# A change to a kernel

A Trainium2 kernel in raw Bass. Each change is traced through the code before it is run; then its result is given, and at the end why.

## The inputs

From the reference program:

~~~python
D_MODEL = 1024
BATCH = 1
SEQ = 256
DEPTH = 2
HEAD_DIM = 64
N_SB_HEADS = 12
SB_WIDTH = N_SB_HEADS * HEAD_DIM
N_MEM_HEADS = 4
MEM_WIDTH = N_MEM_HEADS * HEAD_DIM
MEM_TOKENS = 256
MIX_WIDTH = SB_WIDTH + MEM_WIDTH
POOL_WINDOWS = (2, 4, 8, 16)
N_POOL_GROUPS = len(POOL_WINDOWS)
POOL_WIDTH = SB_WIDTH
POOL_GROUP = POOL_WIDTH // N_POOL_GROUPS
D_FF = -(-8 * D_MODEL // (3 * 256)) * 256
SB_BLOCK = 128
N_A_LAYERS = DEPTH // 2
N_B_LAYERS = DEPTH - N_A_LAYERS
EPS = 1e-6
DEPTH_2 = 1
PLE_DIM = 256
RMS_EPS = 1e-6
A_HEAD_DIM = 64
A_HEADS = D_MODEL // 128
A_WIDTH = A_HEADS * A_HEAD_DIM
MOBA_BLOCK = 256
MOBA_TOPK = 3
Q_CHUNK = 16
REL_BUCKETS = 32
REL_MAX_EXACT = REL_BUCKETS // 2
REL_MAX_DIST = 128
B_HEAD_DIM = 64
B_HEADS = D_MODEL // 128
B_WIDTH = B_HEADS * B_HEAD_DIM
DECAY_RANK = 64
ICLR_RANK = 64
GN_EPS = 64e-5
A_COLS = 4 * A_WIDTH
RW_COLS = 4 * B_WIDTH + DECAY_RANK + ICLR_RANK
IN_COLS = A_COLS + RW_COLS + 2 * D_MODEL
_drawn_inputs = setup_inputs
def setup_inputs(seed=0):
    out = dict(first_inputs(seed))
    for name, value in second_inputs(seed + 1).items():
        if name != "x":
            out[name + "_2"] = value
    return out
def setup_inputs(seed=0):
    import zlib
    import numpy as np
    out = dict(_drawn_inputs(seed))
    spreads = {}
    factors = {'mem_norm': 8.0,
     'b_norm_mix': 6.059,
     'k_k_2': 13.474,
     'ln_x_b_2': 4.283,
     'kv_norm': 3.185,
     'b_norm_ffn': 4.811}
    for name, (base, spread) in spreads.items():
        noise = np.random.default_rng([zlib.crc32(name.encode()), seed]).standard_normal(out[name].shape)
        drawn = base * np.exp(spread * noise) if base else spread * noise
        out[name] = __import__('jax').numpy.asarray(drawn.astype(out[name].dtype))
    for name, factor in factors.items():
        out[name] = (out[name] * factor).astype(out[name].dtype)
    return out
~~~

## The kernel

This version passes the check below. Parts that the changes do not touch are left out, as marked.

~~~python
from contextlib import ExitStack
import numpy as np
import concourse.bass as bass
from concourse import mybir
from concourse.alu_op_type import AluOpType as ALU
ACT = mybir.ActivationFunctionType
F32 = mybir.dt.float32
F32R = mybir.dt.float32r
AX_X = mybir.AxisListType.X
P = 128
D = 1024
T = 256
KD = D // P
HALF = 64
NSB = 12
# ... lines 16 to 18 left out
EPS = 1e-6
# ... lines 20 to 32 left out
N_DN = 2 * KD
# ... lines 34 to 51 left out
U_OUT2 = U_PB + 2
U_EUP = U_OUT2 + 4
U_EGATE = U_EUP + 1
# ... lines 55 to 60 stand in the diff
    g = u
    for u0 in (U_DNA, U_DNB):
        g -= max(0, min(u - u0, N_DN)) - max(0, min(u - u0, N_DN)) // 2
    g += 3 * max(0, min(u - U_EUP, 1)) + max(0, min(u - U_PA, 4))
    return g
# ... lines 66 to 73 left out
N_VEC = _at
# ... lines 75 to 98 left out
def program(nc, io, out):
    ctx = ExitStack()
    with ctx:
        def sem(name):
            return ctx.enter_context(nc.semaphore(name))
# ... lines 104 to 113 left out
        vec = sb("vec", [P, N_VEC])
        gfp = sb("gfp", [P, KD])
        fnsq = sb("fnsq", [P, KD])
        RS = sb("RS", [P, 2, T])
        RSC = sb("RSC", [P, 2, 2])
        RV = sb("RV", [P, T + 2])
        ACC = sb("ACC", [P, 2, T])
        SQT = sb("SQT", [P, 2, T])
        ident = sb("ident", [P, P])
        ones = sb("ones", [P, P])
# ... lines 124 to 145 left out
        GU = sb("GU", [P, 2, 2, T], F32, block1)
# ... lines 147 to 154 left out
        SA = sb("SA", [P, 6, PADW], F32, layer_a)
        SB = sb("SB", [P, 6, PADW], F32, layer_a)
# ... lines 157 to 174 left out
        C = sb("C", [P, 17, T + 1], F32, block2)
        AI = sb("AI", [P, 4, T], F32, block2)
        KK = sb("KK", [P, 4, T], F32, block2)
        BON = sb("BON", [P, 4, T], F32, block2)
        SGT = sb("SGT", [P, 16, T], F32, block2)
# ... lines 180 to 227 left out
        front = ctx.enter_context(nc.psum_tensor("ps01", [P, 2, 512], F32))
        ps = [front[:, 0, :], front[:, 1, :]]
        ps += [ctx.enter_context(nc.psum_tensor(f"ps{i}", [P, 512], F32)) for i in range(2, 6)]
        both = ctx.enter_context(nc.psum_tensor("ps67", [P, 2, 512], F32))
        ps += [both[:, 0, :], both[:, 1, :]]
        PROJ, STAT, LOG, TRA, OUTP = ps[0:2], ps[2], ps[3:5], ps[5], ps[6:8]
# ... lines 234 to 238 left out
        unit_done = sem("unit_done")
        evac_done = sem("evac_done")
# ... lines 241 to 248 left out
        sq_done, stat_done, rv_done, rs_done = sem("sq_done"), sem("stat_done"), sem("rv_done"), sem("rs_done")
# ... lines 250 to 278 left out
        state_done, inverse_done, gn_sq, gn_rv, gn_rs = (sem("state_done"), sem("inverse_done"), sem("gn_sq"),
                                                         sem("gn_rv"), sem("gn_rs"))
# ... lines 281 to 286 stand in the diff
        table = nc.dram_tensor("bias_table", (8, 2 * T), F32).ap()
        block = ctx.enter_context(nc.Block())
        def need(eng, semaphore, count):
            if not isinstance(count, int) or count > 0:
                eng.wait_ge(semaphore, count)
# ... lines 292 to 301 left out
        def width(u):
            return DN_TILES * P if U_DNA <= u < U_DNA + N_DN or U_DNB <= u < U_DNB + N_DN else UNIT
# ... lines 304 to 325 left out
        for h in range(NSB):
            ahead = h % 2 == 1 and h + 1 < NSB
# ... lines 328 to 470 left out
        def _(pe):
# ... lines 472 to 474 left out
            def bank_free(g):
                if not isinstance(g, int) or g >= 2:
                    pe.wait_ge(evac_done, g - 1)
# ... lines 478 to 503 left out
            def tokens(u, s, g, gp, rh, rl, k0=0, between=None):
# ... lines 505 to 519 left out
                last.then_inc(unit_done, 1)
# ... lines 521 to 530 left out
            def stats_both():
                pe.wait_ge(sq_done, 32)
                pe.wait_ge(rv_done, 5)
# ... lines 534 to 537 left out
                last.then_inc(stat_done, 1)
            def stats(n, cols):
                if n == 6:
                    pe.wait_ge(plain_done, 1)
                    pe.wait_ge(rv_done, 6)
                    nc.tensor.matmul(STAT[:, 0:T], ones[:, :], ACC[:, 0, :], start=True, stop=True,
                                     skip_group_check=True).then_inc(stat_done, 1)
                    return
                need(pe, rv_done, n)
                if n < 2:
                    pe.wait_ge(sums_done, n + 1)
                    last = nc.tensor.matmul(STAT[:, 0:T], ones[:, :], ACC[:, n, :], start=True, stop=True,
                                            skip_group_check=True)
                    if n == 0:
                        for i in range(2):
                            last = nc.tensor.matmul(STAT[:, T + i:T + i + 1], ACC[:, 0, i * P:(i + 1) * P], ones[:, 0:1],
# ... lines 554 to 567 stand in the diff
                            last = nc.tensor.matmul(STAT[:, T + i:T + i + 1], ACC[:, b, i * P:(i + 1) * P], ones[:, 0:1],
                                                    start=False, stop=(b == 1), skip_group_check=True)
                last.then_inc(stat_done, 1)
            def simple(rh, rl, k0, ready, kind=channels):
                def unit(u):
                    g = first_group(u)
# ... lines 574 to 578 left out
            def unit_mv(u):
# ... lines 580 to 594 left out
            def half(u, n):
                g = first_group(u)
                if n == 0:
                    bank_free(g)
                dst = PROJ[g % 2][:, n * T:(n + 1) * T]
                if u in V_UNITS:
                    for k in range(KD):
                        if n == 0 and k % 4 == 0:
                            half_ready(u, k // 4)
                        xh, xl = (r[:, k, n * P:(n + 1) * P] for r in (XH, XL))
                        wh, wl = (w[:, u % 4, k * T:(k + 1) * T] for w in (hi, lo))
                        nc.tensor.matmul(dst, xh, wh, start=(n == 0 and k == 0), stop=False, skip_group_check=True)
                        nc.tensor.matmul(dst, xh, wl, start=False, stop=False, skip_group_check=True)
                        last = nc.tensor.matmul(dst, xl, wh, start=False, stop=(k == KD - 1), skip_group_check=True)
                else:
                    half_ready(u, n)
                    for k in range(KD):
                        c = slice((n * KD + k) * P, (n * KD + k + 1) * P)
                        last = product(dst, hi[:, u % 4, c], lo[:, u % 4, c], HH[:, 8 + k, :], HL[:, 8 + k, :],
                                       n == 0 and k == 0, k == KD - 1)
                if n == 1:
                    last.then_inc(unit_done, 1)
            def out_part(j, m, n0, n1):
# ... lines 618 to 630 left out
                if m == 1 and n1 == 8:
                    last.then_inc(unit_done, 1)
            def gu(u0):
                layer = 0 if u0 == U_GUA else 1
                g0 = first_group(u0)
                ready = from_x(8 + 16 * layer)
                def unit(u, s):
# ... lines 638 to 646 left out
                    last.then_inc(unit_done, 1)
                unit(u0, u0 % 4)
                stats(2 + 2 * layer, False)
                over_units(pe, u0 + 1, N_GU - 1, unit)
# ... lines 651 to 665 stand in the diff
                        if k == 0:
                            half_ready(u, 0)
                        if k == 6:
                            half_ready(u, 1)
                        c = slice(k * P, (k + 1) * P)
                        t = h * DN_TILES + k
                        last = wide_product(DOWN[turn], hi[:, s, c], lo[:, s, c], H2[:, :, t, :],
                                            h == 0 and k == 0, h == 1 and k == DN_TILES - 1)
# ... lines 674 to 683 stand in the diff
                layer, h = divmod(g, 4)
                q = HALF * (h % 2)
                return (QM[q:q + HALF, h // 2, :], MK[q:q + HALF, layer, h // 2, :],
                        lambda sj: MV[:, layer, sj, h * HALF:(h + 1) * HALF], q)
            def logits(g):
                if g % 2:
                    return
                pe.wait_ge(evac_done, first_group(U_IN) + 1)
# ... lines 692 to 694 left out
                for i in range(2):
                    for n in (g, g + 1):
                        Q, K, _, _ = operands(n)
# ... lines 698 to 700 left out
            def turn(g):
# ... lines 702 to 720 left out
            def grouped(b):
# ... lines 722 to 724 left out
                src = {0: SA, 1: SB, 2: SA, 3: SB}
# ... lines 726 to 748 left out
            def blogits(g):
# ... lines 750 to 755 left out
                for i in range(2):
                    for n in both:
                        Q, K, _, _ = operands(n)
# ... lines 759 to 778 left out
            def sbz(h):
# ... lines 780 to 786 left out
                for own in (True, False):
                    for n in (h, h + 1):
                        q = HALF * (n % 2)
                        Q, K = QT[q:q + HALF, n // 2, :], KT[q:q + HALF, n // 2, :]
                        if own:
                            nc.tensor.matmul(z_bank(n)[:, 0:P], K[:, P:T], Q[:, P:T], start=True, stop=False,
                                             skip_group_check=True)
                        else:
                            nc.tensor.matmul(z_bank(n)[:, P:3 * P], K[:, 0:P], Q, start=False, stop=False,
                                             skip_group_check=True)
                for n in (h, h + 1):
                    nc.tensor.matmul(z_bank(n)[:, 0:2 * P], unit[:, :], notbefore[:, :], start=False, stop=False,
                                     skip_group_check=True).then_inc(sb_z, 1)
# ... lines 800 to 822 left out
            def keep_busy(n):
                for _ in range(n):
                    nc.tensor.matmul(STAT[:, 0:P], ones[:, :], ones[:, :], start=True, stop=True, skip_group_check=True)
# ... lines 826 to 1084 left out
            def chunks(g):
# ... lines 1086 to 1098 left out
                for ctl in range(2):
                    for hh in range(2):
                        even, odd = rows_of(0), rows_of(1)
# ... lines 1102 to 1133 left out
            def state(g):
# ... lines 1135 to 1147 left out
            def yt(g):
# ... lines 1149 to 1165 left out
            def gn(g):
# ... lines 1167 to 1171 left out
            def gn2(g):
                pe.wait_ge(gn_sq, g + 1)
                token_sums(GN, YQ, 2)
            def gn3(g):
                pe.wait_ge(gn_rs, g + 1)
                to_channels((GN,))
            def pair_of(u0, groups, ready):
                for k0, k1 in groups:
                    for u in (u0, u0 + 1):
                        g = first_group(u)
                        for m in range(2):
# ... lines 1183 to 1186 left out
                            for k in range(k0, k1):
                                ready(k)
                                c = slice((m * KD + k) * P, (m * KD + k + 1) * P)
                                last = product(PROJ[g % 2][:, m * T:(m + 1) * T], hi[:, u % 4, c], lo[:, u % 4, c],
                                               XH[:, k, :], XL[:, k, :], m == 0 and k == 0, k == KD - 1)
                        if k1 == KD:
# ... lines 1193 to 1198 stand in the diff
                    pe.wait_ge(ph_ready, 2)
                half_ready(U_EUP, j // 2)
                rows(U_EUP, first_group(U_EUP) + j, 4 * j, 2, PH, PL).then_inc(part_done if j < 3 else unit_done, 1)
            def unit_pb(u):
                g = first_group(u)
# ... lines 1204 to 1211 left out
                last.then_inc(unit_done, 1)
            def unit_out2(u):
                if u > U_OUT2 + 1:
# ... lines 1215 to 1222 stand in the diff
                elif u == U_EGATE + 3:
                    g = first_group(u)
                    bank_free(g)
                    for m in range(2):
# ... lines 1227 to 1231 left out
                        last.then_inc(half_out if m == 0 else unit_done, 1)
            run({
# ... lines 1234 to 1243 left out
                "logits": logits, "turn": turn, "pv": pv, "grouped": grouped,
                "half": half, "out_part": out_part, "blogits": blogits, "bturn": bturn, "bpv": bpv, "sbz": sbz, "sbcum": sbcum, "sbpv": sbpv,
# ... lines 1246 to 1252 stand in the diff
            def split_hi(u, s, n):
                h = n // 2 if n == UNIT else 6 * P
                if isinstance(u, int) and u == 1:
                    act.wait_ge(one_in, 16)
                elif isinstance(u, int):
# ... lines 1258 to 1268 left out
            def loop_units(u0, n, body):
                if n >= 8:
                    with act.Fori(0, n // 4) as i:
                        for j in range(4):
                            ahead = u0 + j + AHEAD
# ... lines 1274 to 1282 left out
            def ahead(u):
                if U_OUTA <= u < N_UNITS - AHEAD:
                    split_hi(u + AHEAD, (u + AHEAD) % 4, width(u + AHEAD))
# ... lines 1286 to 1288 left out
            def rstd(n, cols):
                act.wait_ge(rv_done, n + 1)
                last = nc.scalar.activation(RS[:, n % 2, :], RV[:, 0:T], ACT.Sqrt)
                if cols:
                    last = nc.scalar.activation(RSC[:, n % 2, :], RV[:, T:T + 2], ACT.Sqrt)
                last.then_inc(rs_done, 1)
            act.dma_start(vec[:, :], io["vec"]).then_inc(vecs_in, 16)
            def mem_in_():
# ... lines 1297 to 1301 left out
                def tiles(k0, k1):
                    for k in range(k0, k1):
                        split_tile(HH[:, 8 + k, :], MEM[:, k, :], vec[:, VEC["mem_norm"] + k:VEC["mem_norm"] + k + 1], eh_ready)
# ... lines 1305 to 1318 left out
            def mem_sum():
                nc.scalar.activation(SQ8[:, 0:4, :], MEM[:, 0:4, :], ACT.Square).then_inc(squared, 1)
            def x_square():
                act.wait_ge(sums_done, 1)
                nc.scalar.activation(SQ8[:, :, :], X[:, :, :], ACT.Square).then_inc(squared, 1)
            def unit_mv(u):
# ... lines 1325 to 1349 left out
            def gu(u0):
                layer = 0 if u0 == U_GUA else 1
                m0 = N_GU * layer
                def lower_terms(u, s):
                    act.wait_ge(unit_done, u + 1)
# ... lines 1355 to 1360 left out
                def hidden(u, s):
# ... lines 1362 to 1367 left out
                    src = GU[:, g, 1, :] if isinstance(m, int) else GU[:, g, 1:2, :]
                    nc.scalar.activation(dst, src, ACT.Copy).then_inc(hh_ready, 1)
# ... lines 1370 to 1374 left out
                for u in range(u0 + N_GU - 5, u0 + N_GU):
                    step(u, u % 4, width(u + AHEAD))
            def down(u0):
                layer = 0 if u0 == U_DNA else 1
# ... lines 1379 to 1385 stand in the diff
                        else:
                            dst, src, gain = (a[:, bass.ds(m, 1)] if a is gains else a[:, bass.ds(m, 1), :]
                                              for a in (XH, X, gains))
# ... lines 1389 to 1402 stand in the diff
                for k in range(4 * part, 4 * part + 4):
                    split_tile(HH[:, 8 + k, :], X[:, k, :], vec[:, c + k:c + k + 1], eh_ready)
            def soft(g):
                act.wait_ge(att_max, g + 1)
                need(act, att_turned, g - 1)
# ... lines 1408 to 1417 left out
            def turn(g):
# ... lines 1419 to 1427 left out
            def grouped(b):
                act.wait_ge(grouped_done, b + 1)
                bank = (LOG[0], LOG[1], OUTP[0])[b]
                for t in (2 * b, 2 * b + 1):
                    c = VEC["a_scale"] + t
                    nc.scalar.activation(HH[:, t, :], bank[:, (t % 2) * T:(t % 2 + 1) * T], ACT.Copy,
                                         scale=vec[:, c:c + 1]).then_inc(mh_ready, 1)
# ... lines 1435 to 1440 left out
            def half(u, n):
                h = UNIT // 2
                v = u + AHEAD
                if n == 0:
                    act.wait_ge(loaded[v % 4], arrived(v))
                nc.scalar.activation(hi[:, v % 4, n * h:(n + 1) * h], raw[:, v % 4, n * h:(n + 1) * h],
                                     ACT.Copy).then_inc(hi_ready, 1)
# ... lines 1448 to 1491 left out
            def split_half(u, half):
                if u < N_UNITS:
                    h = UNIT // 2
                    if half == 0:
                        act.wait_ge(loaded[u % 4], 16 * (u // 4 + 1))
                    nc.scalar.activation(hi[:, u % 4, half * h:(half + 1) * h], raw[:, u % 4, half * h:(half + 1) * h],
                                         ACT.Copy).then_inc(hi_ready, 1)
# ... lines 1499 to 1598 left out
            def tok(g, kind):
# ... lines 1600 to 1604 left out
                else:
                    src = ps[b][:, :].rearrange("p (q h c) -> p h q c", q=4, h=2)
# ... lines 1607 to 1631 left out
            def yt(g):
# ... lines 1633 to 1637 left out
            def gn(g):
                skip(GN)
            def gn2(g):
                skip(GN)
                act.wait_ge(gn_rv, g + 1)
                nc.scalar.activation(NR[:, 0:8], NR[:, 0:8], ACT.Sqrt).then_inc(gn_rs, 1)
            def gn3(g):
# ... lines 1645 to 1649 left out
            def unit_pb(u):
# ... lines 1651 to 1660 left out
                    split_tile(PH[:, k, :], PIN[:, k, :], None, ph_ready)
            def out2_first():
                ahead(U_OUT2)
# ... lines 1664 to 1674 stand in the diff
                    act.wait_ge(part_done, 5 + j)
                else:
                    act.wait_ge(unit_done, U_EUP + 1)
# ... lines 1678 to 1685 stand in the diff
                    split_tile(XH[:, m, :], X[:, m, :], None, xh_ready)
                    if m == 0:
                        eup(3)
                    if m in (3, 5):
                        split_half(U_EGATE + 2, (m - 3) // 2)
                nc.scalar.preload_act_table_set("sigmoid_and_others")
            def unit_egate(u):
# ... lines 1693 to 1697 left out
                if j < 3:
                    act.wait_ge(unit_done, u + 1)
# ... lines 1700 to 1702 left out
                for m in range(2):
                    if m == 0:
                        act.wait_ge(half_out, 1)
                    else:
                        act.wait_ge(unit_done, u + 1)
                    nc.scalar.activation(SIG[:, j % 2, m, :], ps[(g % 2, ST)[m]][:, m * T:(m + 1) * T],
                                         ACT.Sigmoid).then_inc(sig_done, 1)
            run({
                "rw_first": rw_first, "unit_rw": ahead, "unit_lr": ahead, "low": low, "kk": kk, "kk_norm": kk_norm,
                "bonus": bonus, "exps": exps, "z_silu": z_silu, "fill": fill, "fill_split": fill_split, "gate_sig": gate_sig,
                "mlog": mlog, "madd": madd, "mturn": mturn, "mpv": mpv, "tok": tok, "grams": grams, "lv": lv,
                "level_y": level_y, "level_n": level_n, "apply": apply, "chunks": chunks, "sa": sa, "yt": yt,
                "gn": gn, "gn2": gn2, "gn3": gn3, "gn4": gn4, "unit_pb": unit_pb, "unit_out2": unit_out2, "eup": lambda j: eup(j) if j < 3 else None, "out2_first": out2_first, "shift": shift, "tanh": tanh, "keys_in": keys_in, "mix_in": mix_in,
# ... lines 1716 to 1722 stand in the diff
                "half": half, "out_part": out_part, "blogits": bsoft, "bturn": bturn, "bpv": bpv, "sblog": sblog, "sbexp": sbexp, "sbpv": sbpv, "log_table": log_table,
            })
        @block.vector
        def _(dve):
            chain = [0]
            def link(ins):
                chain[0] += 1
                ins.then_inc(dve_chain, 1)
                dve.wait_ge(dve_chain, chain[0])
# ... lines 1732 to 1737 left out
            def ahead(u):
                if U_OUTA <= u < N_UNITS - AHEAD:
                    split_lo(u + AHEAD, (u + AHEAD) % 4, width(u + AHEAD))
# ... lines 1741 to 1747 left out
            def rstd(n, cols, eps=EPS):
                w = T + 2 if cols else T
                dve.wait_ge(stat_done, n + 1)
                need(dve, rs_done, n)
                link(nc.vector.tensor_scalar(RV[:, 0:w], STAT[:, 0:w], 1.0 / D, eps, ALU.mult, ALU.add))
                nc.vector.reciprocal(RV[:, 0:w], RV[:, 0:w]).then_inc(rv_done, 1)
            def scaled(u, dst, n, factor=None, then=True):
                dve.wait_ge(unit_done, u + 1)
                dve.wait_ge(rs_done, n + 1)
                src = bank_of(u).rearrange("p (a b) -> p a b", a=2)
# ... lines 1758 to 1764 left out
            def mem_in_():
# ... lines 1766 to 1770 left out
                def tiles(k0, k1):
                    for k in range(k0, k1):
                        dve.wait_ge(eh_ready, k + 1)
                        c = VEC["mem_norm"] + k
                        lower(HL[:, 8 + k, :], MEM[:, k, :], vec[:, c:c + 1], HH[:, 8 + k, :]).then_inc(el_ready, 1)
# ... lines 1776 to 1831 left out
            def pool(j):
# ... lines 1833 to 1835 left out
                def add(dst, src, by, t0, t1):
# ... lines 1837 to 1863 left out
            def unit_out(u):
# ... lines 1865 to 1870 left out
                src = bank_of(u).rearrange("p (a b) -> p a b", a=2)
# ... lines 1872 to 1886 left out
            def gu(u0):
                layer = 0 if u0 == U_GUA else 1
                m0 = N_GU * layer
                g0 = first_group(u0)
                if layer == 0:
                    dve.wait_ge(table_stored, 16)
                def hidden_in(u, s):
                    dve.wait_ge(lower_in, u + (1 + m0 - u0))
                    banks = GATE_UP[(s - u0) % 2]
                    nc.vector.tensor_tensor(GU[:, s % 2, :, :], GU[:, s % 2, :, :], banks[:, :, 0:T],
                                            ALU.add).then_inc(evac_done, 1)
                    dve.wait_ge(evac_done, u + (g0 - u0 + 1))
# ... lines 1899 to 1917 left out
                dve.wait_ge(rs_done, 3 + 2 * layer)
# ... lines 1919 to 1923 left out
            def down(u0):
                layer = 0 if u0 == U_DNA else 1
                g0 = first_group(u0)
                c = VEC["kv_norm"]
                gains = vec[:, c:c + KD] if layer == 0 else gfp[:, :]
                def tile(a, m):
# ... lines 1930 to 1940 stand in the diff
                        dve.wait_ge(x_part, m + (8 * layer + 1))
                        nc.vector.tensor_tensor(tile(X, m), tile(X, m), lower_, ALU.add).then_inc(x_done, 1)
                        dve.wait_ge(x_done, count)
                        dve.sem_inc(evac_done, 1)
                    late = isinstance(m, int) and m == KD - 1
                    if n and not late:
                        split_lo(u + AHEAD, (s + AHEAD) % 4, n)
                    if odd:
                        dve.wait_ge(xh_ready, m + (16 + 16 * layer + 1))
                        nc.vector.scalar_tensor_tensor(tile(XL, m), tile(X, m), tile(gains, m), tile(XH, m).bitcast(F32),
# ... lines 1951 to 1962 stand in the diff
                    rstd(3, True)
                scaled(u, KT[:, 2 * j:2 * j + 2, :], 3)
# ... lines 1965 to 1970 left out
            def esplit(part):
                c = VEC["b_norm_mix"]
                for k in range(4 * part, 4 * part + 4):
                    dve.wait_ge(eh_ready, 8 + k + 1)
                    lower(HL[:, 8 + k, :], X[:, k, :], vec[:, c + k:c + k + 1], HH[:, 8 + k, :]).then_inc(el_ready, 1)
# ... lines 1976 to 1980 left out
            def soft(g):
                dve.wait_ge(att_exp, g + 1)
                if g < 4:
                    nc.vector.reciprocal(RC[:, g % 2, :], SM[:, g % 2, :]).then_inc(rc_done, 1)
# ... lines 1985 to 1989 left out
            def pv(g):
                if g % 2:
                    t = SBT + (g % 4) // 2
                    count = {1: 1, 3: 8, 5: 15, 7: 16}[g]
                    dve.wait_ge(mh_ready, count)
# ... lines 1995 to 1997 left out
            def half(u, n):
                if n == 1 and u == Q_UNITS[0]:
                    evict_q(u)
                split_half(u + AHEAD, n)
                if n == 1 and u in V_UNITS:
                    evict_v(u)
                elif n == 1 and u != Q_UNITS[0]:
                    evict_q(u)
# ... lines 2006 to 2071 left out
            def take(u, dst, factor=None):
                dve.wait_ge(unit_done, u + 1)
                if factor is None:
                    ins = nc.vector.tensor_tensor(dst, halves(bank_of(u)), twice(RS[:, 1, :]), ALU.mult)
                else:
                    ins = nc.vector.scalar_tensor_tensor(dst, halves(bank_of(u)), factor, twice(RS[:, 1, :]), ALU.mult, ALU.mult)
# ... lines 2078 to 2083 left out
            def split_half(u, half):
                if u < N_UNITS:
                    h = UNIT // 2
                    part = slice(half * h, (half + 1) * h)
                    dve.wait_ge(hi_ready, u * 2 + 1 + half)
                    nc.vector.tensor_tensor(lo[:, u % 4, part], raw[:, u % 4, part], hi[:, u % 4, part].bitcast(F32),
                                            ALU.subtract).then_inc(lo_ready, 1)
# ... lines 2091 to 2306 left out
            def yt(g):
                skip(NB, NA)
            def gn(g):
# ... lines 2310 to 2314 left out
            def gn2(g):
# ... lines 2316 to 2319 left out
            def gn3(g):
# ... lines 2321 to 2336 left out
            def unit_pb(u):
                g = first_group(u)
                for half in range(2):
# ... lines 2340 to 2342 left out
                    else:
                        dve.wait_ge(unit_done, u + 1)
                    dve.wait_ge(gates_done, 8)
                    a, b = SGT[:, 2 * j:2 * j + 2, :], SGT[:, 8 + 2 * j:10 + 2 * j, :]
                    nc.vector.tensor_tensor(b, halves(PROJ[(g + half) % 2][:, :]), b, ALU.mult).then_inc(evac_done, 1)
                    dve.wait_ge(evac_done, g + half + 1)
                    nc.vector.tensor_tensor(a, a, b, ALU.add).then_inc(merged, 1)
                    split_half(u + AHEAD, half)
                    dve.wait_ge(merged, j + 1)
                    for m in (2 * j, 2 * j + 1):
                        dve.wait_ge(xh_ready, 40 + m + 1)
                        lower(XL[:, m, :], SGT[:, m, :], None, XH[:, m, :]).then_inc(xl_ready, 1)
            def out2_first():
                ahead(U_OUT2)
                ahead(U_OUT2 + 1)
# ... lines 2358 to 2384 stand in the diff
            def unit_egate(u):
                j = u - U_EGATE
                dve.wait_ge(evac_done, first_group(u))
                for m0, m1 in ((0, 2),) if j < 3 else ((0, 1), (1, 2)):
                    s = SIG[:, j % 2, m0:m1, :]
                    dve.wait_ge(sig_done, 2 * j + m1)
                    if m1 == 2:
                        dve.sem_inc(evac_done, 1)
                    link(nc.vector.tensor_tensor(s, s, E[:, 2 * j + m0:2 * j + m1, :], ALU.mult))
                    x = X[:, 2 * j + m0:2 * j + m1, :]
                    nc.vector.tensor_tensor(x, x, s, ALU.add).then_inc(out_ready, m1 - m0)
                if j == 0:
                    ahead(U_EGATE + 1)
            run({
# ... lines 2399 to 2412 stand in the diff
                "logits": logits, "soft": soft, "pv": pv, "half": half, "out_part": out_part, "blogits": blogits, "bnorm": bnorm, "bpv": bpv, "sblog": sblog, "sbpv": sbpv,
            })
        @block.gpsimd
        def _(pool):
            chain = [0]
            def link(ins):
                chain[0] += 1
                ins.then_inc(pool_chain, 1)
                pool.wait_ge(pool_chain, chain[0])
# ... lines 2422 to 2435 left out
            def mem_sum():
# ... lines 2437 to 2475 left out
            def residual(n, base):
                def tiles(*_):
                    for m in range(KD):
                        pool.wait_ge(x_done, base + m + 1)
                        squares(n, m, X[:, m, :])
# ... lines 2481 to 2493 left out
            def bias(h):
# ... lines 2495 to 2498 left out
                for i in range(2):
                    src = bass.AP(table.tensor, h * 2 * T + i * P, [[1, P], [1, T]])
# ... lines 2501 to 2508 left out
            def out2(u):
                if u == U_OUT2 + 3:
                    pool.wait_ge(stat_done, 7)
                    base = 32
                    for m in range(6):
                        pool.wait_ge(y_sq, m // 2 + 1)
                        a, q = ACC[:, m % 2, :], SGT[:, m, :]
                        if m < 2:
                            nc.gpsimd.tensor_copy(a, q).then_inc(sq_done, 1)
                        else:
                            pool.wait_ge(sq_done, base + m)
                            nc.gpsimd.tensor_tensor(a, a, q, ALU.add).then_inc(sq_done, 1)
# ... lines 2521 to 2529 left out
def tiles(w):
    k, m = w.shape
    return w.reshape(k // P, P, m // P, P).transpose(0, 2, 1, 3)
# ... lines 2533 to 2535 left out
def token_units(w):
    t = tiles(w)
    k, m = t.shape[:2]
    return t.reshape(k, m // 2, 2, P, P).transpose(1, 3, 0, 2, 4).reshape(-1, P, UNIT)
def ffn_units(w):
# ... lines 2541 to 2548 stand in the diff
    return np.ascontiguousarray(x.reshape(T, -1, P).transpose(2, 1, 0))
def layout(i):
# ... lines 2551 to 2596 left out
~~~

## The check

Each version is built for the chip and then run in the instruction-level simulator with its race detector on. The run must end, and the outputs must be finite and agree with the reference within bounds. A version can fail by a data race, a semaphore race, a deadlock, NaN or inf, wrong values, a read of memory that it has not written, or a refusal by the build. The simulator fills memory that was never written with NaN and refuses most reads of bytes that still belong to an earlier tile.

## Change 1, to the kernel above

~~~diff
--- before.py
+++ after.py
@@ -55,6 +55,8 @@
 N_UNITS = U_EGATE + 4
 UNIT = 16 * P
 DN_TILES = KF // 2
+DN_FIRST = [(0, 0), (1, 0), (0, 1), (1, 1)]
+DN_REST = [(m, h) for m in range(2, KD) for h in range(2)]
 SLOTS = 4
 AHEAD = 2
 def first_group(u):
@@ -281,6 +283,7 @@
         part_done, rest_done, mixed_in, key_mix = sem("part_done"), sem("rest_done"), sem("mixed_in"), sem("key_mix")
         y_sq, sum_taken, half_out = sem("y_sq"), sem("sum_taken"), sem("half_out")
         kk_done, rn_done, scan_done, s_ready = sem("kk_done"), sem("rn_done"), sem("scan_done"), sem("s_ready")
+        root_in = sem("root_in")
         yb_done, ybh_ready, ybl_ready, merged = sem("yb_done"), sem("ybh_ready"), sem("ybl_ready"), sem("merged")
         y_done, p_in, ph_ready, pl_ready, sig_done, out_ready = (sem("y_done"), sem("p_in"), sem("ph_ready"),
                                                                  sem("pl_ready"), sem("sig_done"), sem("out_ready"))
@@ -554,14 +557,19 @@
                                                     start=False, stop=True, skip_group_check=True)
                     last.then_inc(stat_done, 1)
                     return
-                pe.wait_ge(sq_done, 8 * (n - 1) if n < 6 else 8 * (n - 2) - 2)
+                if n == 7:
+                    pe.wait_ge(sq_done, 8 * (n - 2) - 2)
+                    for q, tile in enumerate((ACC[:, 0, :], ACC[:, 1, :], SGT[:, 6, :], SGT[:, 7, :])):
+                        if q == 2:
+                            pe.wait_ge(y_sq, 4)
+                        for i in range(2):
+                            last = nc.tensor.matmul(STAT[:, T + i:T + i + 1], tile[:, i * P:(i + 1) * P], ones[:, 0:1],
+                                                    start=(q == 0 and i == 0), stop=(q == 3), skip_group_check=True)
+                    last.then_inc(stat_done, 1)
+                    return
+                pe.wait_ge(sq_done, 8 * (n - 1))
                 nc.tensor.matmul(STAT[:, 0:T], ones[:, :], ACC[:, 0, :], start=True, stop=False, skip_group_check=True)
                 last = nc.tensor.matmul(STAT[:, 0:T], ones[:, :], ACC[:, 1, :], start=False, stop=True, skip_group_check=True)
-                if n == 7:
-                    pe.wait_ge(y_sq, 4)
-                    for m in (6, 7):
-                        last = nc.tensor.matmul(STAT[:, 0:T], ones[:, :], SGT[:, m, :], start=False, stop=(m == 7),
-                                                skip_group_check=True)
                 if cols:
                     for i in range(2):
                         for b in range(2):
@@ -651,15 +659,12 @@
             def down(u0):
                 layer = 0 if u0 == U_DNA else 1
                 g0 = first_group(u0)
-                def half(u, s):
-                    h = (s - u0) % 2
-                    turn = ((s - u0) % 4) // 2
+                def half(u, s, turn, h):
                     if h == 0:
-                        g = (u - u0) // 2 + g0 if isinstance(u, int) else None
-                        if g is not None:
-                            bank_free(g)
+                        if half_i[0] is None:
+                            bank_free(g0 + turn)
                         else:
-                            pe.wait_ge(evac_done, half_i[0] * 2 + (g0 + turn - 1))
+                            pe.wait_ge(evac_done, half_i[0] * 2 + (g0 + turn + 1))
                     if h == 1:
                         pe.wait_ge(hl_ready, N_GU * (layer + 1))
                     for k in range(DN_TILES):
@@ -674,10 +679,12 @@
                     last.then_inc(unit_done, 1)
                 pe.wait_ge(hl_ready, N_GU * layer + DN_TILES)
                 half_i = [None]
-                with pe.Fori(0, N_DN // 4) as i:
+                for j, (m, h) in enumerate(DN_FIRST):
+                    half(u0 + j, (u0 + j) % 4, m, h)
+                with pe.Fori(0, N_DN // 4 - 1) as i:
                     half_i[0] = i
                     for j in range(4):
-                        half(i * 4 + (u0 + j), (u0 + j) % 4)
+                        half(i * 4 + (u0 + 4 + j), (u0 + j) % 4, j // 2, j % 2)
             def first_k(u):
                 return from_x(16) if u == U_K else None
             def operands(g):
@@ -1193,6 +1200,11 @@
                             last.then_inc(unit_done, 1)
             def out2_first():
                 pair_of(U_OUT2, ((0, 6), (6, 8)), from_x(40))
+            def root():
+                pe.wait_ge(rs_done, 8)
+                for i in range(2):
+                    last = nc.tensor.transpose(STAT[:, i * P:(i + 1) * P], RSC[:, 1, i:i + 1].to_broadcast([P, P]), ident[:, :])
+                last.then_inc(root_in, 1)
             def eup(j):
                 if j == 0:
                     pe.wait_ge(pl_ready, 2)
@@ -1215,8 +1227,6 @@
                     simple(XH, XL, 0, lambda u: None)(u)
             def unit_egate(u):
                 if u == U_EGATE:
-                    pe.wait_ge(rv_done, 8)
-                    keep_busy(8)
                     pair_of(u, tuple((k, k + 1) for k in range(KD)), from_x(48))
                 elif u == U_EGATE + 2:
                     simple(XH, XL, 0, lambda u: None)(u)
@@ -1246,7 +1256,7 @@
                 "rw_first": rw_first, "unit_rw": unit_rw, "unit_lr": unit_lr, "low": low, "kk": kk, "kk_norm": kk_norm,
                 "bonus": bonus, "fill": fill, "mlog": mlog, "mturn": mturn, "mpv": mpv, "tok": tok, "grams": grams, "lv": lv,
                 "level_y": level_y, "level_n": level_n, "apply": apply, "chunks": chunks, "scan": scan, "sa": sa,
-                "state": state, "yt": yt, "gn": gn, "gn2": gn2, "gn3": gn3, "unit_pb": unit_pb, "unit_out2": unit_out2, "out2_first": out2_first, "eup": eup, "unit_egate": unit_egate,
+                "state": state, "yt": yt, "gn": gn, "gn2": gn2, "gn3": gn3, "unit_pb": unit_pb, "unit_out2": unit_out2, "out2_first": out2_first, "eup": eup, "root": root, "unit_egate": unit_egate,
             })
         @block.scalar
         def _(act):
@@ -1379,7 +1389,7 @@
                 def half(u, s, n, m):
                     if n:
                         split_hi(u + AHEAD, (s + AHEAD) % 4, n)
-                    if (s - u0) % 2 == 1:
+                    if m is not None:
                         act.wait_ge(x_done, m + (8 + 16 * layer + 1))
                         if isinstance(m, int):
                             dst, src, gain = XH[:, m, :], X[:, m, :], gains[:, m:m + 1]
@@ -1389,14 +1399,16 @@
                         nc.scalar.activation(dst, src, ACT.Copy, scale=gain).then_inc(xh_ready, 1)
                 c = VEC["kv_norm"]
                 gains = vec[:, c:c + KD] if layer == 0 else gfp[:, :]
-                with act.Fori(0, N_DN // 4 - 1) as i:
+                for j, (m, h) in enumerate(DN_FIRST):
+                    half(u0 + j, (u0 + j) % 4, DN_TILES * P, m if h else None)
+                with act.Fori(0, N_DN // 4 - 2) as i:
                     for j in range(4):
-                        ahead_u = u0 + j + AHEAD
+                        ahead_u = u0 + 4 + j + AHEAD
                         arrivals_at["now"] = (i, {ahead_u % 4: ahead_u})
-                        half(i * 4 + (u0 + j), (u0 + j) % 4, DN_TILES * P, i * 2 + j // 2)
+                        half(i * 4 + (u0 + 4 + j), (u0 + j) % 4, DN_TILES * P, i * 2 + (2 + j // 2) if j % 2 else None)
                 for j in range(N_DN - 4, N_DN):
                     u = u0 + j
-                    half(u, u % 4, width(u + AHEAD) if u + AHEAD < N_UNITS else 0, j // 2)
+                    half(u, u % 4, width(u + AHEAD) if u + AHEAD < N_UNITS else 0, j // 2 if j % 2 else None)
             def esplit(part):
                 c = VEC["b_norm_mix"]
                 act.wait_ge(unit_done, U_K)
@@ -1664,11 +1676,20 @@
                 ahead(U_OUT2 + 1)
             def unit_out2(u):
                 j = u - U_OUT2
-                act.wait_ge(evac_done, first_group(u) + 1)
+                if j == 2:
+                    ahead(u + 1)
                 act.wait_ge(xl_ready, 48)
-                nc.scalar.activation(SGT[:, 2 * j:2 * j + 2, :], SGT[:, 8 + 2 * j:10 + 2 * j, :], ACT.Square).then_inc(y_sq, 1)
-                if 0 < j < 3:
+                if j < 3:
+                    act.wait_ge(evac_done, first_group(u) + 1)
+                    src = SGT[:, 8 + 2 * j:10 + 2 * j, :]
+                else:
+                    act.wait_ge(unit_done, u + 1)
+                    src = PROJ[first_group(u) % 2][:, :].rearrange("p (a b) -> p a b", a=2)
+                nc.scalar.activation(SGT[:, 2 * j:2 * j + 2, :], src, ACT.Square).then_inc(y_sq, 1)
+                if j == 1:
                     ahead(u + 1)
+                if j == 3:
+                    split_half(U_EGATE + 1, 0)
             def eup(j):
                 g = first_group(U_EUP)
                 if j < 3:
@@ -1678,8 +1699,11 @@
                 act.wait_ge(evac_done, g + j)
                 nc.scalar.activation(E[:, 2 * j:2 * j + 2, :], PROJ[(g + j) % 2][:, :].rearrange("p (a b) -> p a b", a=2),
                                      ACT.Copy).then_inc(evac_done, 1)
-                if j < 2:
-                    split_half(U_EGATE + 1, j)
+                if j == 0:
+                    split_half(U_EGATE + 1, 1)
+            def root_column():
+                act.wait_ge(rv_done, 8)
+                nc.scalar.activation(RSC[:, 1, :], RV[:, T:T + 2], ACT.Sqrt).then_inc(rs_done, 1)
             def post():
                 for m in range(KD):
                     act.wait_ge(y_done, m + 1)
@@ -1716,7 +1740,7 @@
                 "p_in": p_in_, "post": post, "unit_egate": unit_egate,
                 "hi": lambda u: split_hi(u, u % 4, UNIT), "split": lambda u: split_hi(u, u % 4, UNIT),
                 "mem_in": mem_in_, "x_in": x_in_, "unit_mk": lambda u: rstd(0, True) if u == 0 else None,
-                "mem_sum": mem_sum, "x_square": x_square, "unit_mv": unit_mv, "stats": lambda n, c: rstd(n, c) if n != 7 else None, "root": lambda: rstd(7, False),
+                "mem_sum": mem_sum, "x_square": x_square, "unit_mv": unit_mv, "stats": lambda n, c: rstd(n, c) if n != 7 else root_column(),
                 "unit_qm": unit_qm, "unit_out": unit_out, "gu": gu, "down": down,
                 "unit_k": ahead, "esplit": esplit,
                 "soft": soft, "norm": norm, "turn": turn, "pv": pv, "grouped": grouped,
@@ -1930,11 +1954,10 @@
                     if isinstance(m, int):
                         return a[:, m:m + 1] if a is gains else a[:, m:m + 1, :]
                     return a[:, bass.ds(m, 1)] if a is gains else a[:, bass.ds(m, 1), :]
-                def half(u, s, n, m):
-                    odd = (s - u0) % 2 == 1
-                    turn = ((s - u0) % 4) // 2
-                    count = m + (8 + 16 * layer + 1)
+                def half(u, s, n, m, turn):
+                    odd = m is not None
                     if odd:
+                        count = m + (8 + 16 * layer + 1)
                         dve.wait_ge(unit_done, u + 1)
                         upper, lower_ = (DOWN[turn][:, n * T:(n + 1) * T].rearrange("p (a b) -> p a b", a=1) for n in range(2))
                         nc.vector.tensor_tensor(tile(X, m), tile(X, m), upper, ALU.add).then_inc(x_part, 1)
@@ -1951,12 +1974,14 @@
                                                        ALU.mult, ALU.subtract).then_inc(xl_ready, 1)
                     if n and late:
                         split_lo(u + AHEAD, (s + AHEAD) % 4, n)
-                with dve.Fori(0, N_DN // 4 - 1) as i:
+                for j, (m, h) in enumerate(DN_FIRST):
+                    half(u0 + j, (u0 + j) % 4, DN_TILES * P, m if h else None, m)
+                with dve.Fori(0, N_DN // 4 - 2) as i:
                     for j in range(4):
-                        half(i * 4 + (u0 + j), (u0 + j) % 4, DN_TILES * P, i * 2 + j // 2)
+                        half(i * 4 + (u0 + 4 + j), (u0 + j) % 4, DN_TILES * P, i * 2 + (2 + j // 2) if j % 2 else None, j // 2)
                 for j in range(N_DN - 4, N_DN):
                     u = u0 + j
-                    half(u, u % 4, width(u + AHEAD) if u + AHEAD < N_UNITS else 0, j // 2)
+                    half(u, u % 4, width(u + AHEAD) if u + AHEAD < N_UNITS else 0, j // 2 if j % 2 else None, (j % 4) // 2)
             def unit_k(u):
                 j = K_UNITS.index(u)
                 if j == 0:
@@ -2358,27 +2383,35 @@
             def unit_out2(u):
                 j = u - U_OUT2
                 dve.wait_ge(unit_done, u + 1)
+                if j == 3:
+                    dve.wait_ge(y_sq, 4)
                 nc.vector.tensor_copy(SGT[:, 8 + 2 * j:10 + 2 * j, :], halves(bank_of(u))).then_inc(evac_done, 1)
                 if 0 < j < 3:
                     ahead(u + 1)
+                if j == 3:
+                    split_half(U_EGATE + 1, 0)
+            def root_column():
+                dve.wait_ge(stat_done, 8)
+                need(dve, rs_done, 7)
+                link(nc.vector.tensor_scalar(RV[:, T:T + 2], STAT[:, T:T + 2], 1.0 / D, EPS, ALU.mult, ALU.add))
+                nc.vector.reciprocal(RV[:, T:T + 2], RV[:, T:T + 2]).then_inc(rv_done, 1)
+                split_half(U_EGATE + 1, 1)
             def p_in_():
                 for k in range(2):
                     dve.wait_ge(ph_ready, k + 1)
                     lower(PL[:, k, :], PIN[:, k, :], None, PH[:, k, :]).then_inc(pl_ready, 1)
             def post():
-                dve.wait_ge(rs_done, 8)
+                dve.wait_ge(root_in, 1)
                 dve.wait_ge(h_ready, 8)
                 def lower_of(m):
                     dve.wait_ge(xh_ready, 48 + m + 1)
                     lower(XL[:, m, :], X[:, m, :], None, XH[:, m, :]).then_inc(xl_ready, 1)
                 for m in range(KD):
                     c = VEC["g_post_2"] + m
-                    link(nc.vector.scalar_tensor_tensor(SGT[:, 8 + m, :], SGT[:, 8 + m, :], vec[:, c:c + 1], RS[:, 1, :],
+                    link(nc.vector.scalar_tensor_tensor(SGT[:, 8 + m, :], SGT[:, 8 + m, :], vec[:, c:c + 1], STAT[:, 0:T],
                                                         ALU.mult, ALU.mult))
                     nc.vector.tensor_tensor(X[:, m, :], X[:, m, :], SGT[:, 8 + m, :], ALU.add).then_inc(y_done, 1)
-                    if m == 0:
-                        split_half(U_EGATE + 1, 1)
-                    else:
+                    if m > 0:
                         lower_of(m - 1)
                 lower_of(KD - 1)
                 ahead(U_EGATE)
@@ -2399,14 +2432,13 @@
                 "rw_first": rw_first, "unit_rw": unit_rw, "unit_lr": unit_lr, "shift": shift, "low": low, "kk": kk,
                 "kk_norm": kk_norm, "keys": keys, "bonus": bonus, "bonus_out": bonus_out, "decays": decays, "hats": hats, "late": ahead, "fill": fill, "fill_split": fill_split,
                 "out2_first": out2_first,
-                "eup": lambda j: split_half(U_EGATE + 1, 0) if j == 1 else None,
                 "mlog": mlog, "madd": madd, "mnorm": mnorm, "mturn": mturn, "mpv": mpv,
                 "tok": tok, "grams": grams, "lv": lv, "level_y": level_y, "level_n": level_n, "apply": apply,
                 "chunks": chunks, "scan": scan, "sa": sa, "yt": yt, "gn": gn, "gn2": gn2, "gn3": gn3, "gn4": gn4,
                 "unit_pb": unit_pb, "unit_out2": unit_out2, "p_in": p_in_, "post": post, "unit_egate": unit_egate,
                 "consts": consts, "table": table_, "lo": split_half, "split": lambda u: split_lo(u, u % 4, UNIT) if u != 2 else None,
                 "mem_in": mem_in_, "x_in": x_in_, "unit_mk": unit_mk,
-                "stats": lambda n, c: rstd(n, c) if n in (6, 7) else None,
+                "stats": lambda n, c: {6: lambda: rstd(6, c), 7: root_column}.get(n, lambda: None)(),
                 "unit_qm": unit_qm, "unit_pool": unit_pool, "pool": pool, "mem_sum": lambda: sum_of(0), "x_sum": lambda: sum_of(1), "grouped": grouped,
                 "unit_out": unit_out, "gu": gu, "down": down,
                 "unit_k": unit_k, "esplit": esplit,
@@ -2541,8 +2573,9 @@
     t = tiles(w).transpose(1, 0, 2, 3)
     return np.stack([t[:KF], t[KF:]], 1).reshape(KF, 16, P, P).transpose(0, 2, 1, 3).reshape(-1, P, UNIT)
 def down_units(w):
-    t = tiles(w).transpose(1, 0, 2, 3)
-    return t.reshape(N_DN, DN_TILES, P, P).transpose(0, 2, 1, 3).reshape(-1, P, DN_TILES * P)
+    t = tiles(w).transpose(1, 0, 2, 3).reshape(KD, 2, DN_TILES, P, P)
+    t = np.stack([t[m, h] for m, h in DN_FIRST + DN_REST])
+    return t.transpose(0, 2, 1, 3).reshape(-1, P, DN_TILES * P)
 def columns(v):
     return v.reshape(-1, P).T
 def on_channels(x):
~~~

### Trace

1. Hunks in order.
- a. `DN_FIRST`, `DN_REST`: unit order (m,h) of the down projection.
- b. New semaphore `root_in`.
- c. PE `stats(7)`: column sums into `STAT[:, T:T+2]` from ACC and `SGT[6]`, `SGT[7]`; waits `sq_done`, `y_sq`.
- d. PE `down.half` takes `turn`, `h`; four static units, then a loop of 3; `evac_done` offset becomes `+1`.
- e. PE `root`: two transposes of `RSC[:,1,i]` broadcast into `STAT[:,0:256]`; `root_in`.
- f. PE `unit_egate` loses `wait_ge(rv_done, 8)` and `keep_busy(8)`.
- g. ACT `down`: same reorder, `m` passed in.
- h. ACT `unit_out2`: j=3 squares straight from `PROJ`; `ahead` and `split_half` move.
- i. ACT `eup` split index; `root_column` writes `RSC[:,1,:]`; ACT "root" entry removed.
- j. DVE `down`: same reorder.
- k. DVE `unit_out2` waits `y_sq` 4 at j=3; `root_column`; `post` waits `root_in` and reads STAT; splits move.
- l. Host `down_units` stacks units in the new order.

2. Down order on PE. N_DN = 16. Static units u0..u0+3 are (0,0),(1,0),(0,1),(1,1), with turn = m. Host slot j holds `t[m,h]` in the same order, so the weights match. In the loop, trip i=0 gives units u0+4..7 as (2,0),(2,1),(3,0),(3,1) with turns 0,0,1,1; trip 2 ends at u0+15 = (7,1). `DN_REST` agrees.

3. Do the two interleaved groups clear each other's bits? `DOWN[0]` starts at unit 0, `DOWN[1]` at unit 1, and `DOWN[0]` resumes at unit 2. The Trainium skill, "PSUM — Partial Sum Buffer", states that a first matmul clears bits only over the bank holding its output. The definition of `DOWN` is left out. DVE reads `DOWN[turn][:, n*T:(n+1)*T]` for n=0,1, which is 512 fp32, a whole 2 KiB bank each. The two turns therefore cannot share a zero region unless they were the same tile.

4. Bank waits. m=0: `bank_free(g0)` waits g0-1; m=1 waits g0. In the loop m = 2+2i+turn needs group m-2 evacuated, count g0+m-1 = g0+2i+turn+1. This equals `half_i[0]*2 + (g0+turn+1)`. Last trip i=2, turn 1: g0+6, evacuation of m=5. `half_i` is set to `[None]` before the static calls.

5. DVE down. Unit u0+2 (m=0) waits `unit_done` u0+3, unit u0+3 (m=1) waits u0+4. Loop i=0, j=1 gives m=2, turn 0; j=3 gives m=3; i=1 gives m=4,5; the tail j=13,15 gives m=6,7 with turns 0,1. The order of m is unchanged, so `x_part`, `x_done`, `xh_ready` counts hold. While DVE reads `DOWN[0]` after unit 2, PE writes `DOWN[1]`: different banks.

6. Cycle test. PE unit u0+2 needs its hi and lo, split at ACT and DVE step u0, which has no x wait. ACT step u0+2 splits u0+4, then waits `x_done` for m=0, which DVE gives after `unit_done` u0+3. PE unit u0+4 waits `evac_done` g0+1 from DVE step u0+2, and its lo comes later in that same step. No wait looks forward to itself. Slot reuse: DVE now splits u0+3 at step u0+1 without a `unit_done` wait; slot (u0+3)%4 held unit u0-1. The bodies of `split_hi` and `split_lo` are left out; the even steps had no such wait either and depend on those bodies. The first_group formula gives u0+3 only 1 or 2, but `down` uses g0 alone.

7. ACT loop arrivals. `arrivals_at["now"] = (i, {ahead_u%4: ahead_u})` with `ahead_u = u0+4+j+AHEAD` is shifted by 4 with the unit index. Use of `arrivals_at` in static calls is left out; the tail units are static as well.

8. `unit_out2`, ACT split order. Let U = U_OUT2, so U_EUP = U+4 and U_EGATE = U+5. `out2_first` splits U+2, U+3. j=1 splits U+4 (`ahead(U+2)`); j=2 splits U+5 first; j=3 gives half 0 of U+6; `eup(0)` gives half 1. `hi_ready` stays in unit order. DVE does U+4, U+5, half 0 of U+6 (waits `hi_ready` 2u+1), then half 1 in `root_column` (waits 2u+2).

9. Slot of U+6 is that of U+2. ACT writes it after `wait_ge(unit_done, U+4)`; DVE likewise after its j=3 wait. Slot of U+5 is that of U+1: ACT at j=2 writes it before the `xl_ready` and `evac_done` waits of that step, but step j=1 waited `evac_done` first_group(U+1)+1, given by DVE after `unit_done` U+2. Closed.

10. PSUM read at j=3. ACT reads `PROJ[g%2]` after `unit_done`; DVE reads the same bank only after `y_sq` 4, the completion of that Square, so no ACT/DVE collision. `evac_done` rises after both reads, so PE's `bank_free` covers ACT. ACT `eup(0)` waits `evac_done` g = first_group(U+3)+1, so increments stay ordered. `SGT[6:8]` is overwritten after `xl_ready` 48; the earlier Square read of it in `post` steps does not exist.

11. `stats(7)`. It waits `sq_done` 38 = 32+6 Pool steps. First matmul `start=True` writes column 256 and clears the bank bits; column 257 is then overwritten with a clear bit; q=1..3 accumulate. Is STAT free? DVE's `rstd(6)` read must precede. The dropped code had no printed wait on `rv_done` other than `need(pe, rv_done, n)`, which stays: 7. Closed for that read. The sum covers SGT 0..5 via ACC, plus 6 and 7.

12. `root_column`. DVE waits `stat_done` 8 and `rs_done` 7, writes `RV[:,T:T+2]`, increments `rv_done` to 8. ACT writes `RSC[:,1,:]`, `rs_done` 8. DVE gives `rv_done` before its `split_half`, which waits on ACT `eup(0)`. The plan lines ordering "stats", "eup", "root" are left out. If ACT runs `root_column` before `eup(0)`, `rv_done` is already given; no cycle either way. "root" existed as a plan event with an ACT handler; it now has a PE one.

13. `root`. The transpose of `RSC[:,1,i]` broadcast gives `out[p, t] = rstd[i*128+t]`, the layout RS had. fp32 in, fp32 out, `ident` is fp32 SBUF. `rs_done` 8 follows DVE's read of STAT through `rv_done` 8. The second transpose may clear bits, not data. Whether a zero-step operand is legal for a PE transpose, the Trainium skill does not say; it is only an element step within a partition.

14. `post`. It reads STAT after `root_in` 1, one PSUM input, legal on VectorE. Does anything write STAT meanwhile? `keep_busy(8)` wrote `STAT[:,0:P]` and is removed with its wait. The last egate unit writes `ps[ST]` for m=1; `ST` is left out, but that unit follows `from_x(48)` waits on XL, written after every STAT read in `post`. PE runs `root` before egate only if the plan says so; ACT formerly needed it before `post`, which egate depends on.

15. Weighing. No printed line yields a fault. The riskiest new access is DVE reading STAT in `post`, closed by `dve.wait_ge(root_in, 1)`, with ACT's direct PROJ read closed by `dve.wait_ge(y_sq, 4)`. Open points are the broadcast transpose operand and unprinted plan order. The forecast is a pass.

Verdict before the run: it passes the check (chance of passing: 66 in 100).

### Result

The version passed the check. It also gave the right result on a Trainium2 chip.

## Why change 1 passed

A near version failed with a data race:

~~~text
PsumBankConflict: PSUM bank conflict (core 0): Activation READ(ps01) and the earlier DVE READ(ps01) both use PSUM bank 0, partitions 0-31, and nothing orders them: the earlier instruction is DVE instruction #957 and engine Activation is only synchronized with DVE instructions through #954.
Prior Instruction I-10056 : DVE TensorCopy wait:S[unit_done]>=135 out=[dt.float32@SGT_set+3584:[[4096, 128], [1, 512]]] in=[dt.float32@ps01_set:[[1024, 128], [1, 512]]]  update:S[evac_done]++1
[cut]
~~~

From that version to this one:

~~~diff
--- before.py
+++ after.py
@@ -2384,4 +2384,6 @@
                 j = u - U_OUT2
                 dve.wait_ge(unit_done, u + 1)
+                if j == 3:
+                    dve.wait_ge(y_sq, 4)
                 nc.vector.tensor_copy(SGT[:, 8 + 2 * j:10 + 2 * j, :], halves(bank_of(u))).then_inc(evac_done, 1)
                 if 0 < j < 3:
~~~

The weakest place is the last `unit_out2` step (j = 3). ACT's Square now reads `PROJ[first_group(u) % 2]` directly after `act.wait_ge(unit_done, u + 1)`, and DVE's `tensor_copy` reads the same bank after the same count. The Trainium skill, "PSUM — Partial Sum Buffer", states the deciding rule: two engines on one bank and quadrant at once collide, reads against reads included. The message agrees.

`dve.wait_ge(y_sq, 4)` separates them. `y_sq` rises once per Square, j = 0 to 3, so 4 is the completion of the PSUM read. The copy's `evac_done` increment then also follows both reads, which keeps later matmuls off the bank.

The near version lacks that wait. Its message names I-10056, a DVE copy from `ps01` waiting on `unit_done>=135` and writing `SGT_set+3584`. That offset is 14 × 256, so `SGT[:, 14:16, :]`, the j = 3 copy. The Activation read is not printed and is likely the Square.

The unguarded copy also stands in the original kernel. There ACT squared the SBUF copy `SGT[:, 8 + 2 * j:10 + 2 * j, :]` after `evac_done`, and did not read the bank in this step.

By that page a collision raises an error and mostly corrupts the reads; the near version on a chip is not run.

The trace in hindsight. Step 10 decided it: it named the shared `PROJ` bank and closed it with `y_sq` 4. Step 15 ranked the STAT read above it, yet the near run failed at `PROJ`. One count is off: step 6 says `first_group` gives u0+3 "only 1 or 2"; it gives exactly g0+1 (3 − 2). Step 14 is loose as well: `lower_of(m - 1)` runs inside the loop of `post`, so only XL tiles 6 and 7 are written after every STAT read, and its conclusion rests on the wait for the last tile. Among the steps resting on left-out lines: 3 (`DOWN`), 6 (`split_hi`, `split_lo`), 7 (`arrivals_at`), 12 (plan order), 13 (default dtype), 14 (`ST`, `from_x`). The passing build and the chip run settle both open doubts for this kernel: the broadcast transpose operand was accepted and gave right values, and the plan order has no cycle.

To carry over. When a change moves an engine's read from an SBUF copy to the PSUM bank itself, list every other engine that reads that bank in the same step, and find a completion wait between the two reads. A shared wait on the matmul's semaphore does not order them.
